# A change to a kernel

A Trainium2 kernel in Tile. Each change is traced through the code before it is run; then its result is given, and at the end why.

## The inputs

From the reference program:

~~~python
D_MODEL = 1024
BATCH = 1
SEQ = 2048
DEPTH = 1
PLE_DIM = 256
MIX_WIDTH = D_MODEL
GDN_WIDTH = MIX_WIDTH // 2
HGRN_WIDTH = MIX_WIDTH - GDN_WIDTH
HEAD_DIM = 128
GDN_HEADS = GDN_WIDTH // HEAD_DIM
HGRN_HEADS = HGRN_WIDTH // HEAD_DIM
CONV_WIDTH = 4
GDN_CHUNK = 64
HGRN_CHUNK = 16
D_FF = 4 * D_MODEL
EPS = 1e-6
OFF_GDN_QKV = 0
OFF_GDN_Z = OFF_GDN_QKV + 3 * GDN_WIDTH
OFF_GDN_A = OFF_GDN_Z + GDN_WIDTH
OFF_GDN_B = OFF_GDN_A + GDN_HEADS
OFF_HG_F = OFF_GDN_B + GDN_HEADS
OFF_HG_I = OFF_HG_F + HGRN_WIDTH
OFF_HG_Q = OFF_HG_I + HGRN_WIDTH
OFF_HG_G = OFF_HG_Q + HGRN_WIDTH
IN_COLS = OFF_HG_G + HGRN_WIDTH
kernel_name = 'hymba_gdn_hgrn2_sandwich_ple'
_drawn_inputs = setup_inputs
def setup_inputs(seed: int = 0) -> dict:
    key = jax.random.key(seed)
    ks = jax.random.split(key, 20)
    f32 = jnp.float32
    nrm = lambda k, shape, scale: scale * jax.random.normal(k, shape, f32)
    gain = lambda k, shape: 1.0 + 0.02 * jax.random.normal(k, shape, f32)
    return {
        'x': jax.random.normal(ks[0], (BATCH, SEQ, D_MODEL), f32),
        'p': jax.random.normal(ks[1], (DEPTH, BATCH, SEQ, PLE_DIM), f32),
        'pre_mix_norm': gain(ks[2], (DEPTH, D_MODEL)),
        'w_in': nrm(ks[3], (DEPTH, D_MODEL, IN_COLS), D_MODEL ** -0.5),
        'gdn_conv': nrm(ks[4], (DEPTH, CONV_WIDTH, 3 * GDN_WIDTH), CONV_WIDTH ** -0.5),
        'gdn_a_log': jnp.log(jax.random.uniform(ks[5], (DEPTH, GDN_HEADS), f32, 1.0, 16.0)),
        'gdn_dt_bias': nrm(ks[6], (DEPTH, GDN_HEADS), 0.1),
        'gdn_norm': gain(ks[7], (DEPTH, HEAD_DIM)),
        'hgrn_lb_logits': nrm(ks[8], (DEPTH, HGRN_WIDTH), 1.0),
        'hgrn_norm': gain(ks[9], (DEPTH, HEAD_DIM)),
        'w_out': nrm(ks[10], (DEPTH, MIX_WIDTH, D_MODEL), MIX_WIDTH ** -0.5),
        'post_mix_norm': gain(ks[11], (DEPTH, D_MODEL)),
        'pre_mlp_norm': gain(ks[12], (DEPTH, D_MODEL)),
        'w_mlp_up': nrm(ks[13], (DEPTH, D_MODEL, D_FF), D_MODEL ** -0.5),
        'w_mlp_down': nrm(ks[14], (DEPTH, D_FF, D_MODEL), D_FF ** -0.5),
        'post_mlp_norm': gain(ks[15], (DEPTH, D_MODEL)),
        'w_ple_proj': nrm(ks[16], (DEPTH, PLE_DIM, D_MODEL), PLE_DIM ** -0.5),
        'ple_norm': gain(ks[17], (DEPTH, D_MODEL)),
        'w_ple_gate': nrm(ks[18], (DEPTH, D_MODEL, D_MODEL), D_MODEL ** -0.5),
    }
def setup_inputs(seed=0):
    import zlib
    import numpy as np
    out = dict(_drawn_inputs(seed))
    spreads = {}
    factors = {'gdn_a_log': 4.188,
     'gdn_dt_bias': 8.0,
     'gdn_norm': 21.2,
     'hgrn_norm': 15.867,
     'post_mix_norm': 10.544,
     'pre_mlp_norm': 14.339,
     'post_mlp_norm': 18.501,
     'ple_norm': 36.394}
    for name, (base, spread) in spreads.items():
        noise = np.random.default_rng([zlib.crc32(name.encode()), seed]).standard_normal(out[name].shape)
        drawn = base * np.exp(spread * noise) if base else spread * noise
        out[name] = __import__('jax').numpy.asarray(drawn.astype(out[name].dtype))
    for name, factor in factors.items():
        out[name] = (out[name] * factor).astype(out[name].dtype)
    return out
~~~

## The kernel

This version passes the check below. Parts that the changes do not touch are left out, as marked.

~~~python
from contextlib import ExitStack
from functools import partial
import numpy as np
import concourse.bass as bass
import concourse.tile as tile
from concourse import mybir
from concourse._compat import with_exitstack
F32 = mybir.dt.float32
F32R = mybir.dt.float32r
BF16 = mybir.dt.bfloat16
U32 = mybir.dt.uint32
AF = mybir.ActivationFunctionType
ALU = mybir.AluOpType
AX = mybir.AxisListType
PSUM = bass.MemoryType.PSUM
DRAM = bass.MemoryType.DRAM
P = 128
# ... lines 18 to 20 left out
QT = 512
NQ = T // QT
NC = QT // P
# ... lines 24 to 27 left out
SB = 32
NB = P // SB
GR = P // (NC * NB)
GC = SB // GR
# ... lines 32 to 37 left out
SHARE = 6
TOGETHER = ((1, 7), (1, 6))
OUT_STEPS = (1, 5) + tuple(range(7, 20)) + (29, 31)
OUT_LAST = (1, 5) + tuple(range(6, 19)) + (20, 24)
MLP_STEPS = (1, 7) + tuple(range(9, 27, 2))
AMID_STEPS = (1, 7) + tuple(range(12, 39, 3))
A_STEPS = ((3, 6, 7, 8, 9, 10, 12, 14) + tuple(range(16, 24)) + (24, 26, 28, 30, 32, 34, 36)
           + tuple(o for c in range(38, 54, 4) for o in (c, c + 1.5, c + 2.5))
           + (53, 55, 57, 59, 60, 61, 63, 64))
I_STEPS = (22,)
B_STEPS = (24, 26, 28, 30, 32, 34, 36, 38, 40, 42, 44, 45, 46, 48, 50, 52, 53, 54, 56, 57)
A_AHEAD = (-8, -6)
A_FIRST = (3, 7, 8, 8, 9, 10, 12, 14) + tuple(range(16, 24)) + (24, 26, 29, 32, 34, 36, 37)
A_LAST = (A_STEPS[:16] + (24, 25, 27, 28, 29, 30, 31) + tuple(range(32, 44))
          + (44, 47, 49, 50, 51, 52, 54, 55))
B_LAST = tuple(range(24, 34)) + (35, 36, 37, 39, 41, 42, 43, 44, 46, 47)
LAST = 44
EMBED_STEPS = (tuple(range(2, 14, 2)) + tuple(range(20, 32, 2)) + tuple(range(36, 48, 2)) + tuple(range(52, 60, 2))
               + tuple(range(66, 78)))
def constants():
    j = np.arange(P)[:, None]
    i = np.arange(P)[None, :]
    c = np.zeros((P, N_CONST, P), np.float32)
    c[:, C_IDENT] = (i == j)
    c[:, C_NEG] = np.where(j <= i, 0.0, -1e30)
    c[:, C_NEG + 1] = np.where((NB - 1 - j // SB) * SB + j % SB <= i, 0.0, -1e30)
    c[:, C_UNIT] = (i % SB == GC * (j % GR) + i // SB)
    for n, s in enumerate(LEVELS):
        if s == 1:
            m = j // 2 == i % (P // 2)
        else:
            m = (j // (2 * s) == i % (P // 2) // s) & (j // s % 2 == i // (P // 2))
        c[:, C_MASK + n] = m
    return c
@with_exitstack
def trunk(ctx, tc, x, xT, pT, vecs, w_in, w_ab, gdn_a_log, gdn_dt_bias, w_out, w_up, w_down,
          w_ple, w_gate, consts, out):
    nc = tc.nc
    V, S, G, PE = nc.vector, nc.scalar, nc.gpsimd, nc.tensor
    cp = ctx.enter_context(tc.tile_pool(name="cp", bufs=1))
    ra = ctx.enter_context(tc.tile_pool(name="ra", bufs=10))
    wctx = ctx.enter_context(ExitStack())
    wp = wctx.enter_context(tc.tile_pool(name="wp", bufs=3, side="right"))
    st = ctx.enter_context(tc.tile_pool(name="st", bufs=2))
# ... lines 82 to 95 stand in the diff
    dec = cp.tile([4, 2], F32, name="dec")
    ident = cst[:, C_IDENT, :]
    negm = cst[:, C_NEG : C_NEG + 2, :]
    unit = cst[:, C_UNIT, :].rearrange("p (g i) -> p g i", i=SB)
    mask = [cst[:, C_MASK + n, : P if n else P // 2] for n in range(len(LEVELS))]
    cols = cp.tile([P, N_ROWS], F32, name="cols")
    ple_w = cp.tile([P, KD], F32, name="ple_w")
    def col(r):
        return cols[:, r : r + 1]
    lg = cols[:, R_LB : R_LB + 4]
    bounds = cp.tile([P, 5, 4], F32, name="bounds")
    lb, lb1, ha, hna, hb = (bounds[:, i] for i in range(5))
    nexpa = cp.tile([4, 1], F32, name="nexpa")
    def vectors():
        ps = bank("ps_rows", pp)
        PE.transpose(ps[:, :N_ROWS], rows, ident[:N_ROWS, :N_ROWS])
        V.tensor_copy(cols, ps[:, :N_ROWS])
        V.tensor_scalar(ple_w, cols[:, R_PLE : R_PLE + KD], 0.5, None, ALU.mult)
        V.tensor_tensor(lb, lg, lg, ALU.subtract)
        S.activation(lb, lb, AF.Exp)
        V.reciprocal(lb1, lb)
        V.tensor_tensor(lb, lb, lb1, ALU.mult)
        V.tensor_tensor(lb, lb, lb, ALU.subtract)
        V.tensor_scalar(ha, lb, -0.5, 0.5, ALU.mult, ALU.add)
        V.tensor_scalar(hna, ha, -1.0, None, ALU.mult)
        V.tensor_tensor(hb, lb, ha, ALU.add)
        S.activation(nexpa, dec[:, 0:1], AF.Exp)
        V.tensor_scalar(nexpa, nexpa, -1.0, None, ALU.mult)
    mhalf = cp.tile([P, NC], F32, name="mhalf")
    V.memset(mhalf, -0.5)
    one = cm.tile([P, P], F32, name="one")
    ones = cp.tile([P, P], F32R, name="ones")
    V.memset(one, 1.0)
    V.tensor_copy(ones, one)
    def rsqrt(v):
        G.tensor_tensor(v, v, mhalf, ALU.pow)
    def split(t, eng, raw):
        S.activation(t[:, 0], raw, AF.Copy)
        eng.tensor_tensor(t[:, 1], raw, t[:, 0], ALU.subtract)
    def weights(name, src, k=KD):
        w = wp.tile([P, 2, k, P], F32R, tag="whl", name=f"w_{name}")
        raw = wp.tile([P, k, P], F32, tag="raw", name=f"raw_{name}", bufs=2)
        nc.sync.dma_start(raw, src)
        split(w, G, raw)
# ... lines 140 to 149 left out
    def gemm(ps, terms):
        n = len(terms)
        for i, (a, b) in enumerate(terms):
            PE.matmul(ps, a, b, start=i == 0, stop=i == n - 1)
    def project(ps, w, xt):
        terms = []
        for k, xk in enumerate(xt):
# ... lines 157 to 196 left out
        for _ in norm_steps(acc, scale, eps, name, out.append):
            pass
        return out[0]
    def tok(q):
        return slice(q * QT, (q + 1) * QT)
# ... lines 202 to 207 left out
    def norm_steps(acc, scale, eps, name, done, pool=None):
# ... lines 209 to 211 left out
        ps = bank(f"nrm_{name}", pool or pp)
        PE.matmul(ps, ones, hl[:, 0, :], start=True, stop=False)
        PE.matmul(ps, ones, hl[:, 1, :], start=False, stop=True)
# ... lines 215 to 228 left out
    def stage_ple(i, name):
# ... lines 230 to 232 left out
        def ready(eng):
            w = wp.tile([P, 2, KD, P], F32R, tag="whl", name=f"w_{name}")
            for half in range(2):
                sl = slice(half * KD // 2, (half + 1) * KD // 2)
# ... lines 237 to 239 left out
    def embed_tile(q, d, w, pt, accs, pool, bufs):
        ps = bank(f"mme_{q}_{d}")
# ... lines 242 to 246 left out
    ctx.enter_context(tc.manual_schedule(engines={mybir.EngineType.PE}))
# ... lines 248 to 282 left out
    def ready_halves(n):
        ready[n] = wp.tile([P, 2, KD, P], F32R, tag="whl", name=f"w_out{n}")
        raw = staged_out.pop(n)
        for sl in (slice(0, KD // 2), slice(KD // 2, KD)):
# ... lines 287 to 296 left out
    with ExitStack() as ectx:
        es = ectx.enter_context(tc.tile_pool(name="es", bufs=1))
# ... lines 299 to 359 left out
    with mixers as mctx:
        mp = mctx.enter_context(tc.tile_pool(name="mp", bufs=1))
        m2 = mctx.enter_context(tc.tile_pool(name="m2", bufs=2))
        def flat(t):
            return t.rearrange("p a b -> p (a b)")
        def mt(name, tag, bufs=1, shape=(P, NC, P)):
            return mp.tile(list(shape), F32, tag=tag, name=name, bufs=bufs)
# ... lines 367 to 369 left out
        um = {lev: mp.tile([P, NC // 2, P], F32, name=f"um{lev}") for lev in (5, 6)}
        part = {lev: mp.tile([P, NC // 2, P], F32, name=f"part{lev}") for lev in (5, 6)}
        xt_full = mp.tile([P, NC, P], F32, name="xt_full")
        for t in (*um.values(), *part.values(), xt_full):
# ... lines 374 to 379 left out
        def x_scale(q):
            ss2 = sm.tile([P, 2, NC], F32, tag="ss2", name=f"ss2_x{q}")
            rows4 = x[tok(q), :].rearrange("(p c) d -> p c d", c=NC)
            halves, loaded = [(c, a) for c in range(NC) for a in range(2)], []
            for i in range(len(halves) + 1):
                if i < len(halves):
                    c, a = halves[i]
# ... lines 387 to 389 left out
                if i:
                    c, a = halves[i - 1]
# ... lines 392 to 410 left out
        def decays(ps, q):
# ... lines 412 to 421 left out
            for c in range(NC):
                V.tensor_tensor_scan(gb[0:4, blk(c)], one[0:4, :], sp[:, blk(c)], 0.0, ALU.mult, ALU.add)
# ... lines 424 to 429 left out
            V.tensor_copy(back.rearrange("p (n b i) -> p n b i", b=NB, i=SB), odd_back(gb))
            yield
            ps = bank(f"ps_gb_{q}", ph)
            for c in range(NC):
                PE.transpose(ps[:, c * 36 : (c + 1) * 36], back[:, blk(c // 2)] if c % 2 else gb[:, blk(c)],
# ... lines 435 to 451 left out
                w, d = col(R_CONV + tap * 12 + j), 3 - tap
                V.scalar_tensor_tensor(acc[:, d:], ps[:, : QT - d], w, acc[:, d:], ALU.mult, ALU.add)
            V.tensor_tensor(acc[:, :3], acc[:, :3], bound[:, j, :], ALU.add)
            y = m2.tile([P, QT], F32, tag=tag, name=f"y_{name}", bufs=bufs)
            def last():
                if back:
                    S.activation(even(y), even(acc), AF.Silu)
                    S.activation(odd(y), odd_back(acc), AF.Silu)
                else:
                    S.activation(y, acc, AF.Silu)
            call(clock[0] + 1, last)
            return y
        def by_pair(t):
            return t.rearrange("p (n two) i -> p n two i", two=2)
        def odd_back(t):
            return t.rearrange("p (n two b i) -> p n two b i", two=2, b=NB, i=SB)[:, :, 1, ::-1]
        def odd(t):
            return t.rearrange("p (n two b i) -> p n two b i", two=2, b=NB, i=SB)[:, :, 1]
        def even(t):
            return t.rearrange("p (n two i) -> p n two i", two=2, i=P)[:, :, 0]
        def turned(src, name, pool=None):
            ps = bank(f"t_{name}", pool)
            for c in range(NC):
                PE.transpose(ps[:, blk(c)], src[:, blk(c)], ident)
            return ps
        def gate(ps, name):
            zt = m2.tile([P, QT], F32, tag="zt", name=f"zt_{name}", bufs=4)
            S.activation(zt, ps, AF.Silu)
            return zt
        def finish(q, h, pso, zt, extra, eps, n):
            og = st.tile([P, QT], F32, tag="late", name=f"og_{n}")
            sq = st.tile([P, QT], F32, tag="acc", name=f"osq_{n}", bufs=3)
            S.activation(sq, pso, AF.Square, scale=P ** -0.5)
            V.tensor_tensor(og, pso, zt, ALU.mult)
            if extra is not None:
                V.tensor_tensor(sq, sq, extra, ALU.add)
            rd = []
            yield from norm_steps(sq, 1.0, eps, n, rd.append)
            yield
            rsb = spread_load(rd[0], n)
            yield
            V.scalar_tensor_tensor(og, og, col(R_GNORM if h < 4 else R_HNORM), rsb, ALU.mult, ALU.mult)
            yield
            nc.sync.dma_start(mixd[q][h], og)
# ... lines 496 to 501 stand in the diff
            nc.sync.dma_start(flat(gf), decay[q][0][h : h + 1, :].broadcast_to([P, QT]))
            yield
            gcol = decay[q][1]
            gc = gcol[:, :, h : h + 1].rearrange("p c o -> p (c o)")
            beta = gcol[:, :, 32 + h : 33 + h].rearrange("p c o -> p (c o)")
            cd = sm.tile([P, NC], F32, tag="cd", name=f"cd_{n}")
            both = sm.tile([P, 2, NC], F32, tag="tail", name=f"tail_{n}")
            tail, eg = both[:, 0], both[:, 1]
            glast = gf[:, :, P - 1]
            S.activation(cd, glast, AF.Exp)
            V.tensor_tensor(tail, glast, gc, ALU.subtract)
            V.tensor_copy(eg, gc)
            S.activation(both, both, AF.Exp)
            ncc = sm.tile([P, NC], F32, tag="cc", name=f"cc_{n}")
            e = mt(f"e_{n}", "e")
            V.tensor_tensor(by_pair(e), by_pair(gf), negm[:, None].broadcast_to([P, NC // 2, 2, P]), ALU.add)
            for c in range(NC):
                S.activation(e[:, c, :], e[:, c, :], AF.Exp, bias=gcol[:, c, 4 + h : 5 + h])
            S.activation(gf, gf, AF.Exp)
            yield
            kT = live.pop("k")
            ssk = sm.tile([P, NC], F32, tag="ssk", name=f"ssk_{n}")
            rk = sm.tile([P, NC], F32, tag="rk", name=f"rk_{n}")
            inv = sm.tile([P, NC], F32, tag="inv", name=f"inv_{n}")
            psk = turned(kT, f"k{n}", pp)
            ktail = mt(f"kt_{n}", "ktail", 2)
            for c in range(NC):
                junk = m2.tile([P, P], BF16, tag="jk", name=f"jk_{n}_{c}")
                S.activation(junk, psk[:, blk(c)], AF.Square, accum_out=ssk[:, c : c + 1])
            for c in range(NC):
                S.activation(ktail[:, c, :], psk[:, blk(c)], AF.Copy, scale=tail[:, c : c + 1])
            yield
            V.tensor_scalar(ssk, ssk, EPS, None, ALU.add)
            V.tensor_copy(rk, ssk)
            rsqrt(rk)
            yield
            V.tensor_tensor(ncc, rk, rk, ALU.mult)
            V.tensor_tensor(ncc, ncc, beta, ALU.mult)
            V.tensor_scalar(ncc, ncc, -1.0, None, ALU.mult)
            V.tensor_tensor(inv, ssk, rk, ALU.mult)
            yield
            qT = live.pop("q")
            q2 = m2.tile([P, QT], F32, tag="q2", name=f"q2_{n}")
            S.activation(q2, qT, AF.Square, scale=(EPS * P) ** 0.5)
            u = mt(f"u_{n}", "u")
            qk = mt(f"qk_{n}", "qk", 2)
            for c in range(0, NC, 2):
                ps = bank(f"kk_{n}_{c}", pp).rearrange("p (a b i) -> p a b i", a=2, b=2)
                for a in range(2):
                    sl = blk(c + a)
                    PE.matmul(ps[:, a, 0, :], kT[:, sl], kT[:, sl], start=True, stop=True)
                    PE.matmul(ps[:, a, 1, :], kT[:, sl], qT[:, sl], start=True, stop=True)
                for a in range(2):
                    mine = e[:, c + a, :].rearrange("p (b i) -> p b i", i=SB)
                    V.scalar_tensor_tensor(u[:, c + a, :].rearrange("p (b i) -> p b i", i=SB),
                                           ps[:, a, 0, :].rearrange("p (b i) -> p b i", i=SB),
# ... lines 558 to 562 left out
            ud = dr.tile([NC, NB, SB, SB], F32, name=f"ud_{n}")
            for b in range(NB):
                sl = slice(b * SB, (b + 1) * SB)
# ... lines 566 to 568 left out
            for g in range(NB):
                S.activation(um[5][rows_of(g), :, rows_of(g ^ 1)], up[rows_of(g), :, g % 2, rows_of(g ^ 1)], AF.Copy)
            for a in range(2):
                S.activation(um[6][halves[a], :, halves[1 - a]], up[halves[a], :, a, halves[1 - a]], AF.Copy)
            sys = mt(f"sys_{n}", "sys", 1, (P, SB, SB))
            nc.sync.dma_start(
                flat(sys), ud.rearrange("c b j i -> (c b) (j i)")[:, None, :].broadcast_to([NC * NB, GR, SB * SB]))
            yield
            pr = mt(f"pr_{n}", "pr", 1, (P, 2 * GC, SB)).rearrange("p (g two) i -> p g two i", two=2)
            xs = mt(f"xs_{n}", "xs", 1, (P, GC, SB))
            fix = mt(f"fix_{n}", "fix", 1, (P, SB // 4, SB))
            above, below = (sys.rearrange("p (m two) i -> p two m i", two=2)[:, r] for r in range(2))
            next_to = bass.AP(sys.tensor, sys.offset + 1, [list(sys.ap[0]), [2 * SB + 2, SB // 2], [1, 1]])
            mine, other = (unit.rearrange("p g (m two) -> p two g m", two=2)[:, r] for r in range(2))
            base = pr.rearrange("p g two (m e) -> p two e g m", e=2)
            V.tensor_copy(base[:, 1, 1], other)
            V.tensor_tensor(base[:, 0, 1], other, next_to.rearrange("p m o -> p o m").broadcast_to([P, GC, SB // 2]),
                            ALU.mult)
            V.tensor_tensor(base[:, 0, 1], base[:, 0, 1], mine, ALU.add)
            V.tensor_copy(xs[:, :, SB - 2 : SB], pr[:, :, :, SB - 1])
            for part_m, part_i in ((slice(SB // 4, SB // 2), slice(SB // 2, SB)), (slice(0, SB // 4), slice(0, SB))):
                width = part_i.stop - part_i.start
                t = fix[:, :, :width]
                V.tensor_tensor(t, below[:, part_m, part_i], next_to[:, part_m].broadcast_to([P, SB // 4, width]), ALU.mult)
                V.tensor_tensor(above[:, part_m, part_i], above[:, part_m, part_i], t, ALU.add)
            psv = turned(live.pop("v"), f"v{n}", pp)
            vt = mt(f"vt_{n}", "vt", 2)
            for c in range(NC):
                S.activation(vt[:, c, :], psv[:, blk(c)], AF.Copy, scale=inv[:, c : c + 1])
            for i in range(0, SB, 2):
                j = SB - 2 - i
                if i:
                    V.tensor_tensor(pr[:, :, :, j + 2 :], xs[:, :, None, j + 2 :].broadcast_to([P, GC, 2, i]),
                                    sys[:, None, j : j + 2, j + 2 :].broadcast_to([P, GC, 2, i]), ALU.mult)
                    V.tensor_reduce(xs[:, :, j : j + 2], pr[:, :, :, j + 1 :], AX.X, ALU.add)
                if i % 4 == 2:
                    yield
            xd = dr.tile([NC, NB, SB, SB], F32, name=f"xd_{n}")
            nc.sync.dma_start(xd.rearrange("c b (g j) i -> (c b g) (j i)", g=GR), flat(xs))
            yield
            xt = mt(f"xt_{n}", "xt", 1, (P, NC, P // 2))
            xn = mt(f"xn_{n}", "xn", 1, (P, NC, P // 2))
            G.memset(xn, 0.0)
            for g in range(NB):
                nc.sync.dma_start(xn[rows_of(g), :, rows_of(g % 2)], xd[:, g].rearrange("c j i -> j c i"))
# ... lines 614 to 651 stand in the diff
            for a in range(2):
                S.activation(xf[halves[a], :, a, halves[1 - a]], psd[halves[a], :, halves[a]], AF.Copy)
            yield
            pso = bank(f"pso_{n}", po)
            for c in range(NC):
                s = state[h]
                psa = bank(f"psa_{n}_{c}", pp)[:, :P]
                PE.matmul(psa, kT[:, blk(c)], s, start=True, stop=True)
                r = m2.tile([P, P], F32, tag="r", name=f"r_{n}_{c}", bufs=1)
                V.scalar_tensor_tensor(r, psa, eg[:, c : c + 1], vt[:, c, :], ALU.mult, ALU.subtract)
                yield
                psb = bank(f"psb_{n}_{c}", pp)[:, :P]
                PE.matmul(psb, xt_full[:, c, :], r, start=True, stop=True)
                w = m2.tile([P, P], F32, tag="w", name=f"w_{n}_{c}")
                S.activation(w, psb, AF.Copy, scale=ncc[:, c : c + 1])
                yield
                pss = bank(f"psc_{n}_{c}", pp)[:, :P]
                PE.matmul(pss, ktail[:, c, :], w, start=True, stop=True)
                s2 = mp.tile([P, P], F32, tag=f"S{h}", name=f"S_{n}_{c}", bufs=2)
                V.scalar_tensor_tensor(s2, s, cd[:, c : c + 1], pss, ALU.mult, ALU.add)
                PE.matmul(pso[:, blk(c)], s, qg[:, blk(c)], start=True, stop=False)
                PE.matmul(pso[:, blk(c)], w, qk[:, c, :], start=False, stop=True)
                state[h] = s2
                yield
            yield from finish(q, h, pso, live.pop("z"), q2, EPS * EPS * P, n)
        def side(t, n, s, late):
            h = n // 2
            return bass.AP(t.tensor, t.offset + (s if late else 0),
                           [list(t.ap[0]), [h - s if late else h + s, 2], [2 * s, h // (2 * s)], [1, s]])
        def side_of_chunks(t, s, late):
            return bass.AP(t.tensor, t.offset + (s if late else 0),
                           [list(t.ap[0]), [QT // 2 - s if late else QT // 2 + s, 2], [P, 2], [2 * s, P // (2 * s)], [1, s]])
        def fold(dst, src, func, scale=1.0):
            for odd in range(2):
                t = src.rearrange("p (n two t) -> p n two t", two=2, t=P)[:, :, odd]
                S.activation(dst[:, odd * QT // 2 : (odd + 1) * QT // 2].rearrange("p (n t) -> p n t", t=P),
                             t[:, :, ::-1] if odd else t, func, scale=scale)
        def hgrn_mixer(q, h, live):
            n = f"h{q}_{h}"
            f, qk, v, zt = (live.pop(x) for x in ("f", "qk", "v", "z"))
            qq, k = qk[:, 0], qk[:, 1]
            att = mt(f"att_{n}", "att")
            columns_of = flat(att)
            both = mt(f"hb_{n}", "hkt", 1, (P, 2, QT // 2))
            g = mt(f"gg_{n}_0", "gg0", 1, (P, QT // 2))
            fv = f.rearrange("p (n two) -> p n two", two=2)
            own = columns_of[:, : QT // 2]
            def by_half(t, s):
                return t.rearrange("p (a n s) -> p a n s", a=2, s=s)
            S.activation(by_half(both[:, 0], 1), side(qq, QT, 1, True), AF.Copy)
            V.tensor_tensor(by_half(own, 1), side(qq, QT, 1, False), side(k, QT, 1, False), ALU.mult)
            V.tensor_tensor(side(k, QT, 1, False), side(k, QT, 1, False), side(f, QT, 1, True), ALU.mult)
            V.tensor_tensor(g, fv[:, :, 0], fv[:, :, 1], ALU.mult)
            V.tensor_tensor(side(qq, QT, 1, False), side(qq, QT, 1, False), side(f, QT, 1, False), ALU.mult)
            V.tensor_tensor(side(qq, QT, 1, True), side(qq, QT, 1, True), by_half(g, 1), ALU.mult)
            yield
            S.activation(by_half(both[:, 1], 2), side(qq, QT, 2, True), AF.Copy)
            yield
            for lev, s in enumerate(LEVELS):
                if lev == 0:
                    continue
                nb = QT // s
                m = nb // 4
# ... lines 715 to 724 stand in the diff
                                    ps0.rearrange("p (a b n s) -> p a b n s", a=2, b=2, s=1), eye, ALU.mult)
                    V.tensor_tensor(side_of_chunks(columns_of, 1, True), chunks[:, :, :, : P // 2, None],
# ... lines 727 to 737 stand in the diff
                    keys = m2.tile([P, QT // 2], F32, tag="keys", name=f"keys_{n}_{lev}")
                    S.activation(keys.rearrange("p (n a s) -> p a n s", a=2, s=2 * s), side(k, QT, 2 * s, False), AF.Copy)
                V.tensor_tensor(side(qq, QT, s, True), side(qq, QT, s, True), early, ALU.mult)
                V.copy_predicated(side_of_chunks(columns_of, s, True),
                                  mask[lev].rearrange("p (a n s) -> p a n s", a=2, s=s).bitcast(U32)[:, :, None]
                                  .broadcast_to([P, 2, 2, P // (2 * s), s]),
                                  ps.rearrange("p a b (n s) -> p a b n s", s=s))
                gv = g.rearrange("p (n two) -> p n two", two=2)
                g2 = mt(f"gg_{n}_{lev}", f"gg{lev}", 1, (P, nb // 2))
                V.tensor_tensor(g2, gv[:, :, 0], gv[:, :, 1], ALU.mult)
                g = g2
                yield
            kt = mt(f"hk_{n}", "hkt")
            S.activation(flat(kt), turned(k, f"hk{n}", ph), AF.Copy)
            yield
            pss = bank(f"pss_{n}", ph)
            s3 = mp.tile([P, NC - 1, P], F32, tag="Sx", name=f"Sx_{n}")
            s = [state[4 + h]] + [s3[:, c] for c in range(NC - 1)]
            s.append(mp.tile([P, P], F32, tag=f"S{4 + h}", name=f"S_{n}", bufs=2))
            for c in range(NC):
                at_c = c % 2 * 2 + c // 2
                PE.matmul(pss[:, blk(c)], kt[:, at_c, :], v[:, at_c, :], start=True, stop=True)
            for c in range(NC):
                at_c = c % 2 * 2 + c // 2
                V.scalar_tensor_tensor(s[c + 1], s[c], g[:, at_c : at_c + 1], pss[:, blk(c)], ALU.mult, ALU.add)
            state[4 + h] = s[NC]
            yield
            pso = bank(f"pso_{n}", po)
            for c in range(NC):
                at_c = c % 2 * 2 + c // 2
                way = slice(None, None, -1 if c % 2 else 1)
                PE.matmul(pso[:, blk(c)], s[c], qq[:, blk(at_c)][:, way], start=True, stop=False)
                PE.matmul(pso[:, blk(c)], v[:, at_c, :], att[:, at_c, way], start=False, stop=True)
                if c % 2:
                    yield
            yield from finish(q, 4 + h, pso, zt, None, EPS, n)
        def to_k(ps, q, h, g, b):
            g["k"] = conv_silu(ps, 4 + h, f"kg{q}_{h}", "kT", 2, True)
        def to_q(ps, q, h, g, b):
            g["q"] = conv_silu(ps, h, f"qg{q}_{h}", "qT", 2, False)
        def to_v(ps, q, h, g, b):
            g["v"] = conv_silu(ps, 8 + h, f"vg{q}_{h}", "vT", 1, True)
        def to_z(ps, q, h, g, b):
            g["z"] = gate(ps, f"zg{q}_{h}")
# ... lines 782 to 794 left out
        def turn_i(q, h, b):
            n = f"h{q}_{h}"
            v = m2.tile([P, NC, P], F32, tag="v", name=f"v_{n}", bufs=2)
            S.activation(flat(v), turned(b.pop("i"), f"i{n}", ph), AF.Copy)
# ... lines 799 to 838 left out
        def early_outs():
            for j, (q, d) in enumerate(order):
# ... lines 841 to 846 left out
                ps, w = bank(f"mmo_{q}_{d}"), ready[load_of[j]]
                for i in range(3 * KD):
                    k, term = i // 3, i % 3
                    PE.matmul(ps, w[:, term // 2, k, :], xin[q][k][:, term % 2, :], start=i == 0, stop=i == 3 * KD - 1)
# ... lines 851 to 870 left out
        def load_x(q):
            rsb = spread_load(x_r[q], f"x{q}", m2, "rsx", 1)
            raws = {}
            def load(k):
                raws[k] = m2.tile([P, QT], F32, tag="ld", name=f"raw_xt{q}_{k}", bufs=2)
                nc.sync.dma_start(raws[k], xT[blk(k), tok(q)])
            def scale(k):
                V.scalar_tensor_tensor(raws[k], raws[k], col(R_PREMIX + k), rsb, ALU.mult, ALU.mult)
            def ready(k):
                t = ra.tile([P, 2, QT], F32R, tag="ring", name=f"xt{q}_{k}")
# ... lines 881 to 903 left out
        def down_sums(g):
            a = [wp.tile([P, 2, QT], F32, tag="raw", name=f"wd{g}_{i}", bufs=2) for i in range(2)]
            for i in range(2):
                nc.sync.dma_start(a[i].rearrange("p c n -> p (c n)"), w_down[blk(g + i * FF // P // 2), :])
# ... lines 908 to 918 left out
                for k, n in enumerate(names):
                    sumd[n, g] = c, k
        per_q = SPT * (1 + 8 * 4)
        starts = [per_q * q + 5 + n * i for q, m, n in ((1, 6, 14), (2, 5, 16), (3, 5, 16)) for i in range(m)]
        for g, t in enumerate(starts):
            at(t, down_sums(g), (0, 4, 6, 10))
        for q in range(1, NQ):
            at(per_q * (q - 1) + 30, x_scale(q), range(0, 22, 2))
            at(per_q * q, load_x(q), range(-9, 0))
            call(per_q * q, boundary)
        for q in range(2):
            at(0, norm_steps(accs[q], 1.0 / D, EPS, f"e{q}", partial(ple_r.__setitem__, q)),
               [4 * q + i for i in (0, 2, 4, 5, 6)])
        with tc.manual_schedule(engines={mybir.EngineType.SP}):
            stage_work(0)
            stage_work(1)
            split_work(0)
            stage_work(2)
            split_work(1)
            for j, (name, key, src, q, h, then, g, b) in enumerate(works):
                split_work(j + 2)
                stage_work(j + 3)
                keep_work(j)
                ps = bank(f"mm_{name}")
                w, xt = split_w.pop(j), xts[q]
                terms = []
                for k, xk in enumerate(xt):
                    terms += [(w[:, 0, k, :], xk[:, 0, :]), (w[:, 0, k, :], xk[:, 1, :]), (w[:, 1, k, :], xk[:, 0, :])]
                nt = len(terms)
                for s in range(SPT):
                    for i in range(s * nt // SPT, (s + 1) * nt // SPT):
                        if i == (2 * s + 1) * nt // (2 * SPT):
                            half()
                        PE.matmul(ps, *terms[i], start=i == 0, stop=i == nt - 1)
                    if s == SPT - 1 and h is None:
                        at(clock[0], decays(ps, q), (0, 2, 3, 5) if q else (0, 2, 4, 7))
                    tick()
                    if s == SPT - 1 and h is not None:
                        then(ps, q, h, g, b)
            outs = early_outs()
            while clock[0] <= last or len(finished) * SPT < clock[0] - end:
                next(outs)
                half()
                next(outs)
# ... lines 963 to 968 stand in the diff
    octx = ctx.enter_context(ExitStack())
    tp = octx.enter_context(tc.tile_pool(name="tp", bufs=2, reuse_waits="tile"))
    beat = [0]
    def later(gen, offsets):
        for o in offsets:
            agenda.setdefault(clock[0] + o, []).append(gen)
    def mm(ps, a, b, start, stop):
        if beat[0] % 8 == 0:
            tick()
        beat[0] += 1
        PE.matmul(ps, a, b, start=start, stop=stop)
    def product(ps, w, xt, start=True, stop=True):
        terms = []
        for wk, xk in zip(w, xt):
            terms += [(wk[0], xk[:, 0, :]), (wk[0], xk[:, 1, :]), (wk[1], xk[:, 0, :])]
        n = len(terms)
        for i, (a, b) in enumerate(terms):
            mm(ps, a, b, start and i == 0, stop and i == n - 1)
    def columns(*tiles):
        return [(t[:, 0, k, :], t[:, 1, k, :]) for t in tiles for k in range(t.shape[2])]
    def ytile(name):
        return f2.tile([P, QT], F32, tag="y", name=name, bufs=16)
    def late(src, name):
        t = st.tile([P, QT], F32, tag="late", name=name)
        nc.sync.dma_start(t, src)
        return t
    h1_r = [None] * NQ
    def rstd_steps(acc, scale, eps, name, done, pool=None, home=None, wait=False):
        hl = st.tile([P, 2, QT], F32R, tag="hl", name=f"hl_{name}", bufs=1)
        split(hl, V, acc)
        yield
        ps = bank(f"nrm_{name}", pool or pp)
        PE.matmul(ps, ones, hl[:, 0, :], start=True, stop=False)
        PE.matmul(ps, ones, hl[:, 1, :], start=False, stop=True)
        r = home() if home else st.tile([P, QT], F32, tag="rsb", name=f"r_{name}", bufs=2)
        t = st.tile([P, QT], F32, tag="sq", name=f"rr_{name}", bufs=1)
        V.tensor_scalar(acc, ps, scale, eps, ALU.mult, ALU.add)
        S.activation(r, acc, AF.Ln)
        S.activation(r, r, AF.Exp, scale=-0.5)
        S.activation(t, r, AF.Square)
        V.tensor_tensor(t, t, acc, ALU.mult)
        V.tensor_scalar(t, t, -0.5, 1.5, ALU.mult, ALU.add)
        V.tensor_tensor(r, r, t, ALU.mult)
        if wait:
# ... lines 1013 to 1063 left out
    def passed(q):
# ... lines 1065 to 1069 left out
        total = yield from residual(q, y_of, rsb, lambda d: xT[blk(d), tok(q)], R_POSTMIX, h1d[q], "p", "h")
        yield from rstd_steps(total, 1.0 / D, EPS, f"h{q}", row_of(h1_r, q), po, wait=True)
    def run(gen):
        for _ in gen:
# ... lines 1074 to 1153 left out
    def two_blocks(*them):
        w = wp.tile([P, 2, KD, P], F32R, tag="whl", name=f"w_u{them[0][0]}")
        halves = [w[:, :, : KD // 2], w[:, :, KD // 2 :]]
        for t, it in zip(halves, them):
            if it:
                u_block(it[0], t, it[1])
        return halves[1]
# ... lines 1161 to 1176 left out
    for j, (q, d) in enumerate(order):
        if j in finished:
            continue
# ... lines 1180 to 1211 left out
        elif order[j] == TOGETHER[0]:
            held = {j + i: bank(f"mmo_{q}_{d}_{i}", pp) for i in range(len(TOGETHER))}
# ... lines 1214 to 1218 left out
        else:
            ps = bank(f"mmo_{q}_{d}", pp)
# ... lines 1221 to 1227 left out
        if all(of != q for of, _ in order[j + 1 :]) and q < 2:
            later(normed(q, made[q], acc, lambda d, q=q: xT[blk(d), tok(q)], R_POSTMIX, h1d[q], "o", "h"),
# ... lines 1230 to 1238 left out
    ctx.enter_context(tc.manual_schedule(engines={mybir.EngineType.SP}))
    bp, blocks = [ctx.enter_context(tc.tile_pool(name="b2", bufs=2, reuse_waits="tile"))], [0]
    def turn_block(shape, dtype, name):
        n, blocks[0] = blocks[0], blocks[0] + 1
        return bp[0 if n % 10 < 2 else 1].tile(shape, dtype, tag="blk", name=name)
# ... lines 1244 to 1246 left out
    def up_weights(half, g, x):
# ... lines 1248 to 1255 left out
        def to(k, raw):
            x[k] = block(f"wu{k}_{n}")
            split(x[k].rearrange("p h k n -> p h (k n)"), V, raw)
        to("11", a["11"])
# ... lines 1260 to 1263 left out
        to("12", a["12"])
# ... lines 1265 to 1267 left out
        to("2", s2)
        yield
        to("3", a["21"])
        yield
        to("22", a["22"])
# ... lines 1273 to 1275 left out
        to("1", s1)
        to("4", s4)
# ... lines 1278 to 1282 left out
    def down_quadrant(i, j, g):
        return w_down[blk(g + NG * j), i * D // 2 : (i + 1) * D // 2]
# ... lines 1285 to 1300 left out
    def up(half, g, x, between, together=False):
# ... lines 1302 to 1308 left out
        pools = (pp, pp, pm, po, pp, pp, pm, po)
        seven = (("11", "11"), ("12", "21"), ("2", "2"), ("3", "3"), ("22", "4"), ("1", "1"), ("4", "22"))
        for i, (w, m) in enumerate(seven):
# ... lines 1312 to 1318 left out
            if together and i == 2:
                rest = seven[2:]
                sums = [bank(f"u{w}_{n}", pool) for (w, m), pool in zip(rest, pools[2:])]
# ... lines 1322 to 1328 left out
            else:
                ps = bank(f"u{w}_{n}", pools[i])
# ... lines 1331 to 1384 left out
    def down(half, between):
# ... lines 1386 to 1404 left out
        for i, (wn, hn) in enumerate(DOWN):
            first = STRASSEN_DOWN or i % 2 == 0
            final = STRASSEN_DOWN or i % 2 == 1
            if first:
                odd = (i if STRASSEN_DOWN else i // 2) % 2
                ps = [bank(f"d{half}_{i}_{d}", (pm, pm, po, po)[d] if odd else pp) for d in range(4)]
            for g in range(NG):
# ... lines 1412 to 1414 left out
                ple_bank[0] = pp if odd else pm
# ... lines 1416 to 1419 left out
                for d in range(4):
                    mm(ps[d], a[:, 0, blk(d)], b[:, 0, :], first and g == 0, False)
                    mm(ps[d], a[:, 0, blk(d)], b[:, 1, :], False, False)
                    mm(ps[d], a[:, 1, blk(d)], b[:, 0, :], False, final and g == NG - 1)
            if STRASSEN_DOWN:
# ... lines 1425 to 1433 left out
                elif i == 4:
                    sums(ps, "21", "22")
                    close(0, y["21"])
                    end(0, pp)
# ... lines 1438 to 1482 left out
    bp.append(ctx.enter_context(tc.tile_pool(name="bp", bufs=8, side="right", reuse_waits="tile")))
    run(gen)
    x = nxt
    def late_embedding(qs):
        views = lambda t: t.rearrange("p h (k n) -> p h k n", n=P)
        w, pts = [], {q: [] for q in qs}
        def get(name, to, src):
            raw = ytile(f"raw_{name}")
            nc.sync.dma_start(raw.rearrange("p (d k n) -> p d k n", k=2, n=P) if to is w else raw, src)
            to.append(next_pool().tile([P, 2, QT], F32R, tag="ring", name=name))
            split(to[-1], V, raw)
        for q in qs:
            for k in range(2):
                get(f"pT{q}_{k}", pts[q], pT[blk(k), tok(q)])
# ... lines 1497 to 1501 left out
        for q in qs:
            for d in range(KD):
                if store:
                    nc.sync.dma_start(*store)
                ps = bank(f"mme_{q}_{d}", ple_bank[0])
# ... lines 1507 to 1517 left out
    for half in range(2):
        for g in range(NG):
            if half == 0 and g == 0:
                continue
# ... lines 1522 to 1526 left out
            else:
                pairs = down_pairs(half)
                between = {2: [pairs], 4: [pairs], 6: [pairs, pairs]}
            if half == 0 and g == 1:
                later(passed(2), list(range(2, 38, 4)) + [40, 46, 50])
            if half == 0 and g == 6:
                later(passed(3), list(range(2, 38, 4)) + [40, 46, 50])
# ... lines 1534 to 1562 left out
    def last_tile(q, d, w):
# ... lines 1564 to 1566 left out
        for a in range(2):
            sl = slice(a * QT // 2, (a + 1) * QT // 2)
            ps = bank(f"mmg_{q}_{d}_{a}", pp)[:, : QT // 2]
# ... lines 1570 to 1574 left out
            puts.append((out[blk(d), q * QT + a * QT // 2 : q * QT + (a + 1) * QT // 2], th))
# ... lines 1576 to 1579 left out
    for half in range(2):
# ... lines 1581 to 1584 left out
        for d in range(KD):
# ... lines 1586 to 1591 left out
            for s, q in enumerate(qs):
                if (q, d) == (NQ - 1, KD - 1):
                    last_tile(q, d, w)
                    continue
                ps = bank(f"mmg_{q}_{d}", pp)
# ... lines 1597 to 1606 left out
                puts.append((out[blk(d), tok(q)], th))
# ... lines 1608 to 1617 left out
def kernel(x, p, pre_mix_norm, w_in, gdn_conv, gdn_a_log, gdn_dt_bias, gdn_norm, hgrn_lb_logits,
# ... lines 1619 to 1639 left out
    for name, v in given:
        v = np.ascontiguousarray(v)
        arrays[f"in_{name}_dram"] = v
        args.append(nc.dram_tensor(f"in_{name}_dram", v.shape, mybir.dt.from_np(v.dtype),
                                   kind="ExternalInput").ap())
    args.append(nc.dram_tensor("out_0_dram", (D, T), F32, kind="ExternalOutput").ap())
# ... lines 1646 to 1649 left out
~~~

## The check

Each version is built for the chip and then run in the instruction-level simulator with its race detector on. The run must end, and the outputs must be finite and agree with the reference within bounds. A version can fail by a data race, a semaphore race, a deadlock, NaN or inf, wrong values, a read of memory that it has not written, or a refusal by the build. The simulator fills memory that was never written with NaN and refuses most reads of bytes that still belong to an earlier tile. Tile gives a tile its slot at its first write; tiles of one tag take their slots in the order in which the code first writes them, while other ready work may be reordered; a deadlock over slots is found when the kernel is built. The race detector takes semaphore waits and drains, with what follows from them, as order. Queue order serves between TensorE's matmuls and transposes, except in the row-tile case below; on another engine it does not order a compute instruction's write after an earlier compute instruction's read, whatever the distance. It also counts as data races, when nothing orders them, two engines on one PSUM bank and 32-partition quadrant, reads included; two matmuls from different row tiles of one tiling mode into one bank and quadrant; and two Pool instructions in which different Q7 cores both read or both write the same 16 partitions, the cores being counted from each operand's start partition. A wait on an engine's compute instruction covers its earlier compute instructions. Most reads of SBUF or PSUM bytes last written under another tensor's name are refused, padding included.

## Change 1, to the kernel above

~~~diff
--- before.py
+++ after.py
@@ -82,14 +82,16 @@
     sm = ctx.enter_context(tc.tile_pool(name="sm", bufs=3))
     dr = ctx.enter_context(tc.tile_pool(name="dr", bufs=1, space=DRAM))
     pm = ctx.enter_context(tc.tile_pool(name="pm", bufs=2, space=PSUM))
-    pp = ctx.enter_context(tc.tile_pool(name="pp", bufs=4, space=PSUM))
-    ph = pp
     po = ctx.enter_context(tc.tile_pool(name="po", bufs=2, space=PSUM))
     def bank(name, pool=None):
         return (pool or pm).tile([P, QT], F32, tag="ps", name=name)
     def blk(c):
         return slice(c * P, (c + 1) * P)
     mixers = ctx.enter_context(ExitStack())
+    pp = mixers.enter_context(tc.tile_pool(name="pp", bufs=3, space=PSUM))
+    ph = pp
+    at_all = mixers.enter_context(tc.tile_pool(name="pa", bufs=1, space=PSUM)).tile([P, QT], F32, name="at_all")
+    V.memset(at_all, 0.0)
     cm = mixers.enter_context(tc.tile_pool(name="cm", bufs=1))
     cst = cm.tile([P, N_CONST, P], F32, name="cst")
     rows = cp.tile([N_ROWS, P], F32, name="rows")
@@ -496,6 +498,8 @@
         halves = [slice(0, P // 2), slice(P // 2, P)]
         def rows_of(g):
             return slice(g * SB, (g + 1) * SB)
+        def strip(g, out, lhsT, rhs):
+            PE.matmul(out, lhsT, rhs, start=True, stop=True, tile_position=(0, g * SB))
         def gdn_mixer(q, h, live):
             n = f"g{q}_{h}"
             gf = mt(f"gf_{n}", "gf")
@@ -614,38 +618,46 @@
             yield
             V.transpose(flat(xt), flat(xn))
             yield
-            def pairs(out, lhsT, rhs):
+            def cross(out, lhsT, rhs):
                 for p in range(2):
-                    PE.matmul(out[:, p], lhsT[:, p], rhs[:, p], start=True, stop=True)
+                    for g in range(NB):
+                        to = halves[1 - g // 2]
+                        strip(g, out[rows_of(g), p, to], lhsT[:, p, rows_of(g)], rhs[:, p, to])
             def two(t):
                 return t.rearrange("p (n two) i -> p n (two i)", two=2)
             def pair_bank(name):
                 return bank(f"{name}_{n}", pp)[:, : QT // 2].rearrange("p (a i) -> p a i", a=2)
-            def ends(t):
-                return bass.AP(t.tensor, t.offset, [list(t.ap[0]), [P, 2], [3 * SB, 2], [1, SB]])
             def half_bank(name):
                 return bank(f"{name}_{n}", pp)[:, : QT // 4].rearrange("p (a i) -> p a i", a=2)
             psp = half_bank("psp5")
-            pairs(psp, um[5], ends(xn))
+            for p in range(2):
+                for g in range(NB):
+                    strip(g, psp[rows_of(g), p, rows_of(1 - g % 2)], um[5][:, p, rows_of(g)],
+                          two(xn)[:, p, rows_of(0 if g % 2 else NB - 1)])
             for g in range(NB):
                 S.activation(part[5][rows_of(g), :, rows_of(g ^ 1)], psp[rows_of(g), :, rows_of(0 if g % 2 else 1)],
                              AF.Copy)
             yield
             psx, pst = half_bank("psx5"), half_bank("pst5")
-            pairs(psx, two(xt), ends(part[5]))
-            pairs(pst, part[5], two(xt)[:, :, SB : 3 * SB])
+            for p in range(2):
+                for g in range(NB):
+                    strip(g, pst[rows_of(g), p, rows_of(g % 2)], part[5][:, p, rows_of(g)],
+                          two(xt)[:, p, rows_of(1 + g % 2)])
+                for g in (1, 2):
+                    strip(g, psx[rows_of(g), p, rows_of(g - 1)], two(xt)[:, p, rows_of(g)],
+                          part[5][:, p, rows_of(0 if g == 1 else NB - 1)])
             for g, to in ((1, 0), (2, 1)):
                 V.tensor_copy(by_pair(xn)[rows_of(g), :, g // 2, rows_of(to)], psx[rows_of(g), :, rows_of(to)])
             for g in range(NB):
                 S.activation(two(xt)[rows_of(g), :, rows_of(1 + g % 2)], pst[rows_of(g), :, rows_of(g % 2)], AF.Copy)
             yield
             psp = pair_bank("psp6")
-            pairs(psp, um[6], two(xn))
+            cross(psp, um[6], two(xn))
             for a in range(2):
                 S.activation(part[6][halves[1 - a], :, halves[a]], psp[halves[1 - a], :, halves[a]], AF.Copy)
             yield
             psd = pair_bank("psd6")
-            pairs(psd, part[6], two(xt))
+            cross(psd, part[6], two(xt))
             xf = by_pair(xt_full)
             for a in range(2):
                 S.activation(xt_full[halves[a], :, halves[a]], xt[halves[a]], AF.Copy)
@@ -715,10 +727,13 @@
                 if lev == 1:
                     ps0 = bank(f"at_{n}_d", ph)[:, : QT // 2]
                     PE.matmul(ps0, one, own, start=True, stop=True)
-                    ps1 = bank(f"at_{n}_{lev}", ph).rearrange("p (c n) -> p c n", c=NC)
+                    near = [slice(j * SB // 2, (j + 1) * SB // 2) for j in range(NB)]
+                    ps1 = at_all.rearrange("p (c n) -> p c n", c=NC)
                     for c in range(NC):
-                        PE.matmul(ps1[:, c, :], k[:, blk(c)], both[:, :, c * P // 2 : (c + 1) * P // 2],
-                                  start=True, stop=True)
+                        for j in range(NB):
+                            strip(j, ps1[rows_of(j), c].rearrange("p (l n) -> p l n", l=2)[:, :, near[j]],
+                                  k[:, c * P + j * SB : c * P + (j + 1) * SB],
+                                  both[:, :, c * P // 2 : (c + 1) * P // 2][:, :, near[j]])
                     chunks = ps1.rearrange("p (a b) n -> p a b n", a=2)
                     eye = bass.AP(ident.tensor, ident.offset, [list(ident.ap[0]), [1, 2], [0, 2], [2, P // 2], [1, 1]])
                     V.tensor_tensor(side_of_chunks(columns_of, 1, False),
@@ -727,11 +742,23 @@
                                     mask[0][:, None, None, :, None].broadcast_to([P, 2, 2, P // 2, 1]), ALU.mult)
                     ps = chunks[:, :, :, P // 2 :]
                 else:
-                    ps = bank(f"at_{n}_{lev}", ph)[:, : QT // 2].rearrange("p (a b n) -> p a b n", a=2, b=2)
+                    ps = at_all[:, lev % 2 * QT // 2 : (lev % 2 + 1) * QT // 2].rearrange("p (a b n) -> p a b n", a=2, b=2)
                     for c in range(2):
-                        queries = bass.AP(qq.tensor, qq.offset + c * P + s,
-                                          [list(qq.ap[0]), [QT // 2 - s, 2], [2 * s, P // (2 * s)], [1, s]])
-                        PE.matmul(ps[:, :, c, :], keys[:, blk(c)], queries, start=True, stop=True)
+                        start = qq.offset + c * P + s
+                        if 2 * s == P:
+                            queries = bass.AP(qq.tensor, start, [list(qq.ap[0]), [QT // 2 - s, 2], [1, s]])
+                            PE.matmul(ps[:, :, c, :], keys[:, blk(c)], queries, start=True, stop=True)
+                            continue
+                        for j in range(NB):
+                            out = ps[rows_of(j), :, c, near[j]]
+                            if s < SB:
+                                queries = bass.AP(qq.tensor, start + j * SB, [
+                                    list(qq.ap[0]), [QT // 2 - s, 2], [2 * s, SB // (2 * s)], [1, s]])
+                            else:
+                                out = ps[rows_of(j), j % 2, c, rows_of(j // 2)]
+                                queries = bass.AP(qq.tensor, start + j % 2 * (QT // 2 - s) + j // 2 * 2 * s,
+                                                  [list(qq.ap[0]), [1, s]])
+                            strip(j, out, keys[:, c * P + j * SB : c * P + (j + 1) * SB], queries)
                 late, early = (side(g, nb, 1, x).broadcast_to([P, 2, m, s]) for x in (True, False))
                 V.tensor_tensor(side(k, QT, s, False), side(k, QT, s, False), late, ALU.mult)
                 if 2 * s < P:
@@ -963,6 +990,7 @@
                 tick()
             outs.close()
             nc.sync.dma_start(*held_y.pop())
+    pp = ctx.enter_context(tc.tile_pool(name="pq", bufs=4, space=PSUM))
     ctx.enter_context(tc.tile_pool(name="pad", bufs=1)).tile([P, 48], F32, name="pad")
     second.append(ctx.enter_context(tc.tile_pool(name="rb", bufs=18, reuse_waits="tile")))
     f2 = ctx.enter_context(tc.tile_pool(name="f2", bufs=1, reuse_waits="tile"))
~~~

### Trace

1. Hunks in order.
- Pools: `pp` goes from 4 banks in `ctx` to 3 in `mixers`, and `ph` aliases it. A one-bank pool `pa` holds `at_all`, which is memset to 0.
- `strip` is new: a matmul with `tile_position=(0, g * SB)`.
- GDN inverse: `pairs` and `ends` are replaced by strips into `psp5`, `psx5`, `pst5`, and by `cross` into `psp6` and `psd6`.
- HGRN level 1: `ps1` becomes `at_all`, written by 4 strips per chunk.
- HGRN other levels: `ps` becomes half of `at_all`, written by strips, or whole when `2 * s == P`.
- After the mixers: a new `pp` named `pq`, 4 banks.

2. PSUM space. In the mixers, pm 2 + po 2 + pp 3 + pa 1 = 8 banks of 2 KiB, which is the limit. Afterwards, pm 2 + po 2 + pq 4 = 8, opened after `with mixers as mctx` ends. `pool or pp` in `norm_steps` is looked up at the call, so later callers see `pq`. With 3 banks, can the pp users block each other? The largest group visible in one GDN step is `psx` and `pst`, two banks, whose readers follow without a yield between. Nothing printed holds four, though some users are in left-out lines.

3. `strip` legality. In `strip(g, out[rows_of(g)...], lhsT[:, p, rows_of(g)], ...)` the stationary operand has 128 rows and 32 columns, and the output starts at partition 32g. The Trainium skill's tensor engine page asks that the row of the tile position match the operands' start (0) and the column match the output's start (32g). Both hold. All strips have row tile 0, so the collision between different row tiles does not arise; different column tiles may share a bank. Each product has start=True and stop=True, so a cleared written-bit loses no partial sum.

4. Level 5, `psp`. Strips write, for g = 0: partitions 0-31, columns 32-63 from xn columns 96-127. For g = 1: columns 0-31 from xn columns 0-31. The old `ends(xn)` gave block 0 = columns 0-31 and block 1 = columns 96-127, so the values match. The reader takes `rows_of(0 if g % 2 else 1)`: g = 0 block 1, g = 1 block 0, g = 3 block 0. The strips write exactly these blocks.

5. Level 5, `pst` and `psx`. `pst` is written at block g % 2 from xt block 1 + g % 2, and is read at `rows_of(g % 2)`. The old rhs started at column 32, so block 0 was xt block 1. `psx` is written for g = 1 at block 0 and g = 2 at block 1. Its reads are `for g, to in ((1, 0), (2, 1))`, the same places. The rhs is part[5] block 0, then block 3, as `ends` gave. Both close.

6. Level 6, `psp`. `cross` writes `out[rows_of(g), p, to]` with `to = halves[1 - g // 2]`. g = 0 and 1 write partitions 0-63, columns 64-127; g = 2 and 3 write partitions 64-127, columns 0-63. The reader is `psp[halves[1 - a], :, halves[a]]`: a = 0 takes partitions 64-127, columns 0-63; a = 1 takes partitions 0-63, columns 64-127. Every byte read is written.

7. Level 6, `psd`. The same `cross(psd, part[6], two(xt))` writes partitions 0-63 at columns 64-127 and partitions 64-127 at columns 0-63. The reader, unchanged, is `S.activation(xf[halves[a], :, a, halves[1 - a]], psd[halves[a], :, halves[a]], AF.Copy)`. For a = 0 it takes partitions 0-63, columns 0-63; for a = 1, partitions 64-127, columns 64-127. These are the opposite quarters. Is the reader's choice the meaningful one? `two(xt)` puts the even chunk in columns 0-63 and the odd chunk in 64-127. The destination for a = 0 is chunk 0 of the pair, so the product must use columns 0-63. The old `pairs` wrote all 128 columns, so both diagonal and cross quarters existed. Now the diagonal quarters are not written by any instruction under the name psd6.

8. What do those bytes hold? `pair_bank` takes a fresh pp tile for `psd6_{n}`. The first 256 fp32 columns of the bank are in its view, and the unwritten ones are columns 0-63 and 128-191 on partitions 0-63, and 64-127 and 192-255 on partitions 64-127. With 3 pp slots, earlier tiles have already used the pool: `ps_rows`, the turned k and v, the kk products, psp5, psx5, pst5, psp6. The read thus meets bytes last written under another tensor's name, or bytes never written. `start=True` clears only written-bits, not data, as the Trainium skill's PSUM page states, so it does not initialise the other quarters. No memset of psd exists. This happens in the first GDN mixer, for both p, on every schedule.

9. HGRN level 1 and `at_all`. Strip j writes partitions 32j.., columns l, 16j..16j+15 for each chunk. The mask `j // 2 == i % 64` keeps key row 32j+r at column 16j + r//2, inside the strip. For s = 2 the mask `j // 4 == i % 64 // 2` also falls in 16j..16j+15. The other bytes are multiplied by 0 in `mask[0]` or not selected in `copy_predicated`, and hold the memset's 0 or earlier scores under the same name `at_all`. Because at_all persists, its unwritten reads close on `V.memset(at_all, 0.0)`.

10. HGRN upper levels. For s = 16, strip j covers 16 columns for both a, from 32 tokens starting at `start + j * SB`; 2s = 32 gives one block of 16, a count of SB // 32 = 1. For s = 32, the mask needs a = j % 2 and column block j // 2; the output is `ps[rows_of(j), j % 2, c, rows_of(j // 2)]` and the query start is a(QT/2 - s) + (j//2)·64, matching. For s = 64 the full product is kept. The halves alternate by `lev % 2`, and scores are consumed in the same segment as they are written. PE against VectorE on the bank is a tracked same-tile dependency.

11. Ranking. Steps 2 to 6, 9 and 10 close. Step 7 does not: `cross` suits `psp6` but covers the wrong quarters of `psd6`, and the ScalarE copy reads unwritten parts of a reused bank. It is certain on every schedule and comes before any output comparison. The forecast is a refused read of memory that this tile never wrote.

Verdict before the run: it reads memory that it has not written, or goes out of bounds (chance of passing: 3 in 100).

### Result

The version read memory that it had not written, or went out of bounds.

~~~text
RuntimeError: Attempt to read data for psum tensor psd6_g0_0_1564 (id: 49) accessed memory that's potentially conflicting with
  - kk_g0_1_0_1473 (line 87, id: 45)
~~~

## Trying a fix

Steps 7 and 8 found this fault. The refused tile `psd6_g0_0_1564` is the `psd` of `cross(psd, part[6], two(xt))`; the message's `kk_g0_1_0_1473` is the other head's kk product, tile c = 0, which left its bytes in the reused bank.

~~~diff
--- before.py
+++ after.py
@@ -619,8 +619,8 @@
             V.transpose(flat(xt), flat(xn))
             yield
-            def cross(out, lhsT, rhs):
+            def cross(out, lhsT, rhs, other):
                 for p in range(2):
                     for g in range(NB):
-                        to = halves[1 - g // 2]
+                        to = halves[g // 2 ^ other]
                         strip(g, out[rows_of(g), p, to], lhsT[:, p, rows_of(g)], rhs[:, p, to])
             def two(t):
@@ -653,10 +653,10 @@
             yield
             psp = pair_bank("psp6")
-            cross(psp, um[6], two(xn))
+            cross(psp, um[6], two(xn), 1)
             for a in range(2):
                 S.activation(part[6][halves[1 - a], :, halves[a]], psp[halves[1 - a], :, halves[a]], AF.Copy)
             yield
             psd = pair_bank("psd6")
-            cross(psd, part[6], two(xt))
+            cross(psd, part[6], two(xt), 0)
             xf = by_pair(xt_full)
             for a in range(2):
~~~

With 0, strips 0 and 1 write columns 0-63 and strips 2 and 3 columns 64-127 of `psd`, exactly the quarters its copies read; `psp` keeps its placement. The number of matmuls, banks and slots is unchanged. The remaining risk is that the first failure hid one in the HGRN strips on `at_all`, which read bytes beyond the strips; the memset and masks, as recounted, cover those, so a pass is likely. Chance of passing: 86 in 100.

The patched version passed the check.

The run confirms the repair: the copies of `psd` now find every quarter that they read written, and no second fault appeared. It does not show a chip's behaviour, since the patched version was not run on one. There are four GDN heads, so the tile in the message belongs to one other head, head 1, and not to the only other one. The patch cures the fault. It adds no order and gives up no part of the change. The printed level 5 strips already match their readers, so they need no mending.

## Why change 1 failed

The check refuses most reads of SBUF or PSUM bytes last written under another tensor's name, the `psd` copy's among them, and that rule decides the case. Before the change, `pairs` ran each product over all the columns of its operand, so the diagonal and the cross quarters of `psd` were both written and the unchanged copy was safe.

A chip would be harmed too (not run). The Trainium skill's page on PSUM says that first_mm clears bits, not data, and that unwritten bytes stay readable. The copy would put stale values into `xt_full`, and `PE.matmul(psb, xt_full[:, c, :], r, start=True, stop=True)` would use them.

The trace in hindsight. The forecast of the failure was right. Step 7 decided it, by setting the quarters that `cross` writes against those that the `psd` copy reads; step 8 gave the unwritten columns correctly and listed the kk products among the pool's earlier users. Step 2 leaned on left-out lines for the demand on three `pp` banks, and step 10 on automatic tracking for `at_all` between TensorE and VectorE. The patched version keeps the smaller pool, `at_all` and the level 5 and HGRN strips, and it passes, which settles those doubts for the check.

To carry over. When full-width matmuls are cut into strips that write only part of a PSUM tile, list for each call the partition and column ranges written against those its own readers take; a helper shared by two products may suit one reader's ranges and miss the other's. A range that is read but not written by the call must have been written earlier in the same tile, as the memset does for `at_all`, and where it holds only filler or stale values, these must not reach the result.
